# A change to a kernel

A Trainium2 kernel in raw Bass. Each change is traced through the code before it is run; then its result is given, and at the end why.

## The inputs

From the reference program:

~~~python
D_MODEL = 1024
BATCH = 1
SEQ = 256
DEPTH = 1
N_HEADS_ATTN = 8
HEAD_DIM = 64
D_ATTN = N_HEADS_ATTN * HEAD_DIM
Q_BLOCK = 128
D_SSM = D_MODEL // 2
SSM_GROUP = 16
N_SSM_GROUPS = D_SSM // SSM_GROUP
SSM_STATE = 64
DT_MIN = 1e-3
DT_MAX = 1e-1
N_EXPERT_GROUPS = 4
EXPERTS_PER_GROUP = 8
N_EXPERTS = N_EXPERT_GROUPS * EXPERTS_PER_GROUP
TOP_K = 2
D_EXPERT = D_MODEL // 4
D_IN_PROJ = 3 * D_ATTN + N_HEADS_ATTN + D_SSM + 2 * D_MODEL
EPS = 1e-6
NEG_INF = -1e30
DEPTH_2 = 2
N_MIXERS = 2
MEM_LEN = 256
MEM_HEADS = 4
MEM_WIDTH = MEM_HEADS * HEAD_DIM
MIX_WIDTH = D_MODEL - MEM_WIDTH
CONV_WIDTH = 31
MOBA_HEADS = MIX_WIDTH // HEAD_DIM
MOBA_BLOCK = 256
MOBA_TOPK = 3
Q_CHUNK = 64
N_GROUPS = 4
EXPERT_TOPK = 2
D_EXPERT_2 = 512
LN_EPS = 1e-5
DEEPNORM_ALPHA = (2 * DEPTH_2) ** 0.25
DEEPNORM_BETA = (8 * DEPTH_2) ** -0.25
N_CONV_LAYERS = (DEPTH_2 + 1) // 2
N_MOBA_LAYERS = DEPTH_2 // 2
_drawn_inputs = setup_inputs
def setup_inputs(seed=0):
    out = dict(first_inputs(seed))
    for name, value in second_inputs(seed + 1).items():
        if name != "x":
            out[name + "_2"] = value
    return out
def setup_inputs(seed=0):
    import zlib
    import numpy as np
    out = dict(_drawn_inputs(seed))
    spreads = {}
    factors = {'norm_mix_g': 3.116,
     'q_norm_g': 8.0,
     'k_norm_g': 5.363,
     'ssm_A_re': 64.0,
     'ssm_B_re': 3.074,
     'ssm_C_re': 2.871,
     'b_router_group': 12.714,
     'b_router_expert': 14.719,
     'conv_dw_b_2': 5.36,
     'conv_ln_g_2': 74.06,
     'conv_ln_b_2': 71.112,
     'b_rg_2': 7.703,
     'b_re_2': 21.683,
     'norm_ffn_g': 3.304}
    for name, (base, spread) in spreads.items():
        noise = np.random.default_rng([zlib.crc32(name.encode()), seed]).standard_normal(out[name].shape)
        drawn = base * np.exp(spread * noise) if base else spread * noise
        out[name] = __import__('jax').numpy.asarray(drawn.astype(out[name].dtype))
    for name, factor in factors.items():
        out[name] = (out[name] * factor).astype(out[name].dtype)
    return out
~~~

## The kernel

This version passes the check below. Parts that the changes do not touch are left out, as marked.

~~~python
from contextlib import ExitStack
import numpy as np
import concourse.bass as bass
from concourse import mybir
ALU = mybir.AluOpType
ACT = mybir.ActivationFunctionType
AX = mybir.AxisListType
F32 = mybir.dt.float32
I32 = mybir.dt.int32
P = 128
D = 1024
KD = D // P
T = 256
TH = T // P
HD = 64
NE, NG, EPG = 32, 4, 8
NR = NG + NE
TOP_K = 2
GROUP = {"e1": 4, "e2": 2, "e3": 2}
CAPS = {e: P // x for e, x in GROUP.items()}
STEPS = {e: NE // x for e, x in GROUP.items()}
# ... lines 22 to 25 left out
BLOCK = 32
NJ = 16
NQ = 4
HALF_T = 128
LEVELS = 7
SIGMOID_AT = 8
SHARED = 5
KEYS_AT, VALUES_AT = 2, 3
TAPS = 31
# ... lines 35 to 42 stand in the diff
NBUF1 = 4
ALPHA = (2 * 2) ** 0.25
MASKED = -1e30
TWO_PI_HI = 6.28125
TWO_PI_LO = 2 * np.pi - 6.28125
ROUND = 1.5 * 2 ** 23
SIN_MAX = 3.1415925
VEC = {}
_n = 0
for _name, _w in (("mix_g", KD), ("qg", 1), ("kg", 1), ("a_re", NJ), ("a_im", NJ), ("log_dt", NJ),
                  ("d_skip", NQ), ("dw_b", MT), ("ln_g", MT), ("ln_b", MT), ("dw_w", MT * TAPS),
# ... lines 54 to 56 left out
NVEC = _n
# ... lines 58 to 62 left out
FIRST_LOADS = {"e1": (0, 1, 2, 3, 4, 5, 6, 7, 8, 9, 10, 11), "e2": (3, 4, 5, 0, 2, 1), "e3": (1, 2, 3, 4, 0, 5)}
# ... lines 64 to 67 left out
def _build(ctx, nc, ins, out):
    def sb(name, shape, dt=F32):
        return ctx.enter_context(nc.sbuf_tensor(name, shape, dt))
    sems = {}
    def flag(name):
        if name not in sems:
            sems[name] = ctx.enter_context(nc.semaphore(name))
        return sems[name]
    ring = sb("ring", [P, NSLOT, SLOT])
    ring_flat = ring[:, :, :].rearrange("p s n -> p (s n)")
    x_sb = sb("x_sb", [P, TH, D])
    xT = sb("xT", [P, KD, T])
    ident = sb("ident", [P, P])
    ones_row = sb("ones", [P, 2 * P])
    ones = ones_row[:, 0:P]
    before = sb("before", [P, P])
    mask = sb("mask", [P, TH, T])
    no_sum = sb("no_sum", [P, 512], mybir.dt.bfloat16)
    col_id = sb("col_id", [P, NIDS])
    vec = sb("vec", [P, NVEC])
    rows = sb("rows", [P, 2, D])
    head_sel = rows[:, 0, :].rearrange("p (h t) -> p h t", h=8)
    nF = sb("nF", [P, T])
    mem_k = sb("mem_k", [P, 2, T])
    mem_v = sb("mem_v", [P, TH, 256])
    wr = sb("wr", [P, KD, NR])
    brow = sb("brow", [P, 8 + 3 * NR])
    small = sb("small", [P, 256])
    ovf = sb("ovf", [P, 2 * NOVF + 2], I32)
    split = sb("split", [P, NE // 2], I32)
    slot_id = sb("slot_id", [P, 2, P])
    group_in = sb("group_in", [P, TH, NG])
    expert_in = sb("expert_in", [P, TH, NE])
    arena = sb("arena", [P, 15360])
    def at(off, *dims):
        n = int(np.prod(dims))
        a = arena[:, off:off + n]
        if len(dims) == 1:
            return a
        names = "abcd"[:len(dims)]
        return a.rearrange(f"p ({' '.join(names)}) -> p {' '.join(names)}",
                           **{c: d for c, d in zip(names[:-1], dims[:-1])})
    V = lambda name: vec[:, VEC[name][0]:VEC[name][1]]
# ... lines 111 to 115 left out
    mixedT = at(4096, KD, T)
# ... lines 117 to 125 left out
    b_rows = ring[:, 4, 0:1024].rearrange("p (c q s) -> p c q s", c=2, q=NQ)
    c_cols = ring[:, 4, 1024:2048].rearrange("p (c j n) -> p c j n", c=2, j=NJ)
    P_buf = rows[:, :, :].rearrange("p a (b t) -> p (a b) t", b=4)
    PT_buf = sb("PT_buf", [P, 2, T])
    gatez = at(0, MT, T)
    hpad = at(2048, MT, PAD + T)
    conv = at(3840, MT, T)
    sq = at(5376, MT, T)
# ... lines 134 to 140 stand in the diff
    qz3m = at(6144, 4, T)
    xh = at(0, TH, D)
    S = at(2048, 2, TH, P)
    Sw = at(2560, 2, TH, P)
    SwT = at(3072, T)
    xg = at(3328, 2, KD, P)
    sg = at(5376, 512)
    hT = at(5888, 4, P)
# ... lines 149 to 158 left out
    w_memv = at(10880, KD, 256)
    gain = rows[:, 0, :]
    mem_tok = at(9216, TH, D)
    memT = at(13312, KD, T)
    wf = sb("wf", [P, KD, 8])
    e_tab = sb("e_tab", [P, LEVELS + 1, 2, NJ])
    ssm_s = sb("ssm_s", [P, 16, NJ])
# ... lines 166 to 201 left out
    psum = ctx.enter_context(nc.psum_tensor("psum", [P, 8, 512], F32))
    bank_full = [flag(f"bank_full{b}") for b in range(8)]
    bank_free = [flag(f"bank_free{b}") for b in range(8)]
    plan, uses = {}, [0] * 8
    def use(name, bank):
        plan[name] = (bank, uses[bank])
# ... lines 208 to 255 left out
        use((name + "rank",), 7)
    plan_moe("e1")
    before_moe = {"e1": list(uses)}
    use(("memk",), 5)
    use(("memv",), 6)
    plan_turn("x2T", 4)
    use(("qm2",), 4)
# ... lines 263 to 269 stand in the diff
    for n in range(4):
        use(("res2", n), 2 + n)
    plan_moe("e2")
    before_moe["e2"] = list(uses)
    plan_turn("x3T", 4)
    use2("qm3")
    for th in range(TH):
# ... lines 277 to 289 left out
    def open_bank(pe, *name):
        b, m = plan[name]
        if m:
            pe.wait_ge(bank_free[b], m)
        return b
    def close_bank(ins, *name):
        ins.then_inc(bank_full[plan[name][0]], 1)
    def full(eng, *name):
        b, m = plan[name]
        eng.wait_ge(bank_full[b], m + 1)
        return psum[:, b, :]
    def read_out(ins, *name):
        ins.then_inc(bank_free[plan[name][0]], 1)
    def evacuated(eng, *name):
        b, m = plan[name]
# ... lines 305 to 311 left out
    for n in range(3):
        last_use[f"c{n}"] = ("conv", 2 * n + 1)
# ... lines 314 to 318 left out
    for part, (names, width) in enumerate(zip(STREAM, (3, NSLOT, NSLOT))):
        for n, c in enumerate(names):
            s = PLACES[part][n % width]
# ... lines 322 to 331 left out
    def load_chunk(sp, c):
        s, _, prior = where[c]
# ... lines 334 to 340 left out
    def chunk(pe, c, inner):
        s, before_, _ = where[c]
        pe.wait_ge(loaded[2 * s], 16 * (before_ + 1))
        return ring[:, s, :].rearrange("p (k n) -> p k n", n=inner)
    def moe_slots(e, u):
        if e == "e1":
            return [(hs, 2, u) for hs in (6, 7, 8, 9, 10, 11, 0, 1, 4, 5, 2, 3)]
        return [(2 * w, 2, u) for w in range(6)]
# ... lines 349 to 355 stand in the diff
        "vec": ["x_ms", "h_tok", "ssm_adt", "ssm_angle", "ssm_powers2", "powers_im5", "powers_im6", "ssm_state0",
                "ssm_state1", "qk_ms", "f_abs", "qk_tok", "logf"] + [f"ssm_state{n}" for n in range(2, 2 * NQ)] + ["y_ssm", "x1_0", "x1_1", "x1_ms0", "e1_tok0", "x1_2", "x1_3", "x1_ms1", "e1_tok1a", "e1_tok"] + moe_steps("e1")
        + ["x2_0", "x2"] + [f"glu_in{n}" for n in range(MT)] + ["conv_done", "conv_off0", "conv_off2", "conv_off4", "conv_var"]
        + normed("ln21", "e2") + moe_steps("e2") + ["ln22_var0", "ln22_var1", "x3_0", "x3"] + normed("ln31", "e3") + moe_steps("e3")
        + ["ln32_var0", "ln32_var1", "x_final0", "x_final"],
# ... lines 361 to 367 stand in the diff
        assert milestones[who][said[who]] == name, (name, milestones[who][said[who]])
        said[who] += 1
        eng.sem_inc(finished[who], 1)
    def after(eng, who, name):
        eng.wait_ge(finished[who], milestones[who].index(name) + 1)
    per_step = {"S": 2, "gathA": 1, "gathB": 1, "xgA": 1, "xgB": 1, "silu": 1, "h": 1, "T": 1, "hT": 1, "Sw": 1, "SwT": 1,
                "down": 1, "outA": 1, "outB": 1, "scattered": 1}
    ahead = ("S", "gathA", "gathB", "xgA", "xgB")
    def before_layer(e, name):
        return sum(per_step[name] * (STEPS[x] + (name in ahead)) for x in GROUP if x < e)
    SEED = 1
    def moe_wait(eng, e, name, value):
        eng.wait_ge(flag("moe_" + name), value + (before_layer(e, name) + SEED))
    heads_before = {"at1": 0, "at2": 8, "at3m": 12, "at3": 16}
# ... lines 382 to 389 left out
    def _(sp):
        sp.dma_start(x_sb[:, :, :], ins["x"].rearrange("(h p) d -> p h d", p=P)).then_inc(flag("x_loaded"), 16)
        sp.dma_start(vec[:, :], ins["vec"]).then_inc(small_sem, 16)
# ... lines 393 to 395 left out
        for jj in range(4):
            r = slice(32 * jj, 32 * jj + 32)
            for c_ in range(2):
                own = ins["b_blk"][c_].rearrange("p (q j) s -> p q j s", q=NQ)[r, :, jj, :]
                sp.dma_start(b_rows[r, c_, :, :], own).then_inc(flag("b_loaded"), 16)
# ... lines 401 to 403 left out
        for part, e in enumerate(("e1", "e2", "e3")):
            if part == 0:
                full(sp, "y", NQ - 1)
            base = moe_used[e]
            X = GROUP[e]
            last = STEPS[e] // 2 - 1
            def load_group(u, step, i):
                for w, (hs, per, at_u) in enumerate(moe_slots(e, u)):
                    sp.wait_ge(used[hs], i * per + (base[hs] + at_u + SEED))
# ... lines 413 to 427 left out
            with sp.If(n > 0):
                with sp.Fori(0, n) as k:
                    for w, (hs, per, _) in enumerate(moe_slots(e, 0)):
                        expert = sp.value_load(ovf[0:1, bass.ds(k * X + (NOVF + w % X), 1)], min_val=0, max_val=NE - 1)
                        sp.wait_ge(used[hs], moe_used[e][hs] + STEPS[e] // 2 * per + SEED)
# ... lines 433 to 439 left out
        for th, name in enumerate(("x_final0", "x_final")):
            after(sp, "vec", name)
# ... lines 442 to 444 left out
    def _(po):
        made = flag("pool_made")
        n = [0]
        def step(ins_):
            n[0] += 1
            ins_.then_inc(made, 1)
            po.wait_ge(made, n[0])
        step(po.memset(ident[:, :], 0.0))
        step(po.affine_select(out=ident[:, :], in_=ident[:, :], compare_op=ALU.not_equal, fill=1.0, base=0,
                              pattern=[[-1, P]], channel_multiplier=1))
        finish(po, "pool", "ident")
        step(po.memset(no_sum[:, :], 0.0))
        finish(po, "pool", "no_sum")
        step(po.memset(ones_row[:, :], 1.0))
        step(po.memset(before[:, :], 1.0))
        step(po.affine_select(out=before[:, :], in_=before[:, :], compare_op=ALU.is_gt, fill=0.0, base=0,
                              pattern=[[1, P]], channel_multiplier=-1))
        step(po.memset(mask[:, :, :], 0.0))
        for h in range(TH):
            step(po.affine_select(out=mask[:, h, :], in_=mask[:, h, :], compare_op=ALU.is_ge, fill=MASKED,
                                  base=P * h, pattern=[[-1, T]], channel_multiplier=1))
        step(po.iota(col_id[:, :], pattern=[[1, NIDS]], base=0, channel_multiplier=0,
                     allow_small_or_imprecise_dtypes=True))
        for c0, first, width in ((0, 2 * BLOCK, BLOCK), (BLOCK, 3 * BLOCK, BLOCK), (2 * BLOCK, 0, 2 * BLOCK)):
            for x in range(2):
                step(po.iota(slot_id[:, x, c0:c0 + width], pattern=[[(1, -1)[x], width]], base=(first, P - 1 - first)[x],
                             channel_multiplier=0, allow_small_or_imprecise_dtypes=True))
        for a in (group_in, expert_in):
            step(po.memset(a[:, :, :], 1.0))
            step(po.memset(a[:, :, 0:1], 0.0))
        step(po.memset(rows[:, 0, :], 1.0))
        step(po.affine_select(out=head_sel, in_=head_sel, compare_op=ALU.is_equal, fill=0.0, base=0,
# ... lines 477 to 482 stand in the diff
        after(po, "vec", "ssm_powers2")
        pw = powers
        step(po.memset(pw[:, 0, :, 0:1], 1.0))
        step(po.memset(pw[:, 1, :, 0:1], 0.0))
        scratch = at(6144, 2, NJ * HALF_T // 2)
        for k in range(LEVELS):
            Lk = 1 << k
            er = e_pow(k, 0).unsqueeze(2).broadcast_to([P, NJ, Lk])
            ei = e_pow(k, 1).unsqueeze(2).broadcast_to([P, NJ, Lk])
# ... lines 492 to 494 left out
            if k > SHARED:
                after(po, "vec", f"powers_im{k - 1}")
            step(po.tensor_tensor(t1, pr, er, ALU.mult))
            step(po.tensor_tensor(t2, pi, ei, ALU.mult))
            step(po.tensor_tensor(pw[:, 0, :, Lk:2 * Lk], t1, t2, ALU.subtract))
            if k < SHARED:
                step(po.tensor_tensor(t1, pr, ei, ALU.mult))
                step(po.tensor_tensor(t2, pi, er, ALU.mult))
# ... lines 503 to 508 stand in the diff
        for name in per_step:
            pe.sem_inc(flag("moe_" + name), SEED)
        for s in used:
            pe.sem_inc(s, SEED)
        for e in ("e1", "e2", "e3"):
            pe.sem_inc(flag(e + "_ovf_pe"), OVF_PE)
        def turn_to_T(name, src, ready=None, which=range(4)):
            for n in which:
                th, kk = n // 2, n % 2
                if ready and ready[n]:
                    after(pe, "vec", ready[n])
                b = open_bank(pe, name, n)
                for k in range(4):
                    last = pe.transpose(psum[:, b, k * P:(k + 1) * P], src[:, th, (4 * kk + k) * P:(4 * kk + k + 1) * P], ident[:, :])
                close_bank(last, name, n)
# ... lines 524 to 526 left out
        def to_T(w, cols, name, rhs, K=KD):
            b = open_bank(pe, *name)
            for n, c in enumerate(cols):
                for k in range(K):
                    last = mm(psum[:, b, n * T:(n + 1) * T], w[:, k, c * P:(c + 1) * P], rhs[:, k, :],
                              start=(k == 0), stop=(k == K - 1))
            close_bank(last, *name)
        def to_tok(w, c0, c1, name, th, lhs, k0=0, K=KD, start=True, stop=True, close=True):
            b = open_bank(pe, *name) if start else plan[name][0]
            for k in range(K):
                last = mm(psum[:, b, 0:c1 - c0], lhs[:, k0 + k, th * P:(th + 1) * P], w[:, k, c0:c1],
                          start=(start and k == 0), stop=(stop and k == K - 1))
            if close:
                close_bank(last, *name)
            return last
        def attention(name, heads, qz, kT, v, causal, forget=False, between=iter(())):
            N = 2 * heads
            def unit(n):
                p, th, j = n // 4, n // 2 % 2, n % 2
                return 2 * p + j, th, (P if causal and th == 0 else T)
            nbuf, buf = buffers(name)
            LAG = nbuf - 1
            for n in range(N + LAG + 2):
                if n < N:
                    h, th, W = unit(n)
                    b = open_bank(pe, name, "score", n)
                    last = mm(psum[:, b, 0:W], qz[:, h, th * P:(th + 1) * P], kT(h)[:, 0:W], start=True, stop=not forget)
                    if forget:
                        last = mm(psum[:, b, 0:W], head_sel[:, h, :], nF[:, 0:W], start=False, stop=True)
                    close_bank(last, name, "score", n)
                for _ in range(2):
                    next(between, None)
                m = n - LAG - 2
                if m >= 0:
                    h, th, W = unit(m)
                    p = m // 4
                    evacuated(pe, name, "pt", m)
                    b = open_bank(pe, name, "pv", p) if m % 4 == 0 else plan[(name, "pv", p)][0]
                    for s in range(W // P):
                        last = mm(psum[(h % 2) * HD:(h % 2 + 1) * HD, b, th * P:(th + 1) * P], v(s, h),
                                  PT_buf[:, m % 2, s * P:(s + 1) * P], start=(s == 0), stop=(s == W // P - 1))
                    if m % 4 == 3:
                        close_bank(last, name, "pv", p)
                m = n - LAG
                if 0 <= m < N:
                    h, th, W = unit(m)
                    b = open_bank(pe, name, "pt", m)
                    attn_wait(pe, name, "probs", m + 1)
                    for s in range(W // P):
                        last = pe.transpose(psum[:, b, s * P:(s + 1) * P], P_buf[:, buf(m), s * P:(s + 1) * P], ident[:, :])
                    close_bank(last, name, "pt", m)
            for _ in between:
                pass
        def to_T_steps(w, cols, name, rhs, K=KD, at_once=1):
# ... lines 581 to 603 left out
        def moe(e, tok):
# ... lines 605 to 642 left out
            moe_wait(pe, e, "S", 1)
# ... lines 644 to 656 left out
            def step_(u, i, keys=False, values=False):
# ... lines 658 to 671 left out
                moe_wait(pe, e, "xgA", c(1))
                for g in range(2):
# ... lines 674 to 677 left out
                    if g == 0:
                        moe_wait(pe, e, "hT", c(0))
                    else:
                        moe_wait(pe, e, "SwT", c(0))
# ... lines 682 to 684 left out
                    for k in range(KD):
                        if g == 0 and k == 4:
                            moe_wait(pe, e, "xgB", c(1))
                        for n in blocks:
# ... lines 689 to 696 left out
                            if k == KD - 1 and (e == "e1" or n in (1, 3)):
                                last.then_inc(used[slots[X * g + (n if e == "e1" else n == 1)][0]], 1)
                moe_wait(pe, e, "S", c(4, 2))
                moe_wait(pe, e, "outA", c(0))
                gather(1 - u, 0)
                moe_wait(pe, e, "h", c(1))
# ... lines 703 to 705 left out
                moe_wait(pe, e, "outB", c(0))
# ... lines 707 to 710 left out
                moe_wait(pe, e, "hT", c(1))
# ... lines 712 to 714 left out
                for half in range(2):
                    moe_wait(pe, e, ("xgA", "xgB")[half], c(2))
                    for f in range(F):
                        for n in blocks:
# ... lines 719 to 726 left out
                            if half and f == F - 1 and (e == "e1" or n in (1, 3)):
                                last.then_inc(used[slots[2 * X + (n if e == "e1" else n == 1)][0]], 1)
                    if half == 0:
                        last.then_inc(flag("moe_down"), 1)
                moe_wait(pe, e, "SwT", c(1))
                moe_wait(pe, e, "outA", c(1))
                for half in range(2):
                    if half:
                        moe_wait(pe, e, "outB", c(1))
# ... lines 736 to 746 left out
            moe_wait(pe, e, "xgA", STEPS[e] + 1)
            moe_wait(pe, e, "xgB", STEPS[e] + 1)
# ... lines 749 to 791 left out
            moe_wait(pe, e, "scattered", STEPS[e])
# ... lines 793 to 838 left out
        last = mm(psum[0:8, b, 0:T], brow[0:1, 0:8], ones_row[0:1, :], start=False, stop=True)
# ... lines 840 to 869 left out
        def glu_and_ssm():
            for _ in range(4):
                yield
            pe.wait_ge(flag("gelu"), NQ)
            for n in range(2):
                yield from to_T_steps(chunk(pe, "glu", 512), (2 * n, 2 * n + 1), ("glu", n), yg, 4, 2)
            for _ in range(2 * (SIGMOID_AT + 3) - 12):
                yield
            after(pe, "vec", "y_ssm")
            for n in range(4):
                yield from to_T_steps(chunk(pe, "ps", D), (2 * n, 2 * n + 1), ("ps", n), y_ssm, 4, 2)
# ... lines 881 to 885 left out
        attention("at1", 8, qz1, lambda h: kT1[:, h // 2, :], lambda s, h: v_tok[:, s, h * HD:(h + 1) * HD], True, True,
                  between=glu_and_ssm())
# ... lines 888 to 894 left out
        residual("res1", ("wo0", "wo1"), mixedT, "e1", xh)
        moe("e1", xh)
        turn_to_T("x2T", x_sb, ("x2_0", None, "x2", None))
        wait_T("x2T")
        w = chunk(pe, "c3", 512)
        to_T(w, (0, 1), ("qm2",), xT)
        def conv_in(n):
            w = chunk(pe, f"c{n // 2}", 512)
            to_T(w, (2 * (n % 2), 2 * (n % 2) + 1), ("conv", n), xT)
        for n in range(MT):
            conv_in(n)
# ... lines 906 to 928 stand in the diff
        for k in range(MT):
            last = mm(psum[:, b, 0:T], ones[:, :], conv[:, k, :], start=(k == 0), stop=(k == MT - 1))
        close_bank(last, "mean")
        b = open_bank(pe, "var")
        for k in range(MT):
            if k % 2 == 0:
                pe.wait_ge(flag("conv_sq"), k // 2 + 1)
            last = mm(psum[:, b, 0:T], ones[:, :], sq[:, k, :], start=(k == 0), stop=(k == MT - 1))
        close_bank(last, "var")
        for p in range(2):
            evacuated(pe, "at2", "pv", p)
        w = [chunk(pe, c, D) for c in ("w2o0", "w2o1")]
        for ks in (range(MT, KD), range(MT)):
            for n in range(4):
# ... lines 943 to 945 left out
                b = open_bank(pe, "res2", n) if ks[0] else plan[("res2", n)][0]
                for k in ks:
                    if ks[0] == 0 and n == 0:
                        pe.wait_ge(flag("conv_out"), k + 1)
                    last = mm(psum[:, b, :], yT[:, k, th * P:(th + 1) * P], w[k // 4][:, k % 4, hf * 512:(hf + 1) * 512],
                              start=(k == MT), stop=(k == MT - 1))
                if ks[0] == 0:
                    close_bank(last, "res2", n)
# ... lines 954 to 963 left out
        def more_projections():
            yield from to_T_steps(chunk(pe, "m0", 512), (2, 3), ("mq", 1), xT)
            yield from to_T_steps(chunk(pe, "m1", 512), (0, 1), ("mq", 2), xT)
        attention("at3m", 4, qz3m, lambda h: mem_k[:, h // 2, :], lambda s, h: mem_v[:, s, h * HD:(h + 1) * HD], False,
                  between=more_projections())
# ... lines 969 to 1006 left out
        attention("at3", 12, qz3, lambda h: kT3[:, h // 2, :], lambda s, h: v3[:, s, h * HD:(h + 1) * HD], True,
                  between=first_outputs())
# ... lines 1009 to 1015 left out
    def _(ac):
        act = ac.activation
        chain = flag("act_chain")
        n_chain = [0]
        def step(ins_):
            n_chain[0] += 1
            ins_.then_inc(chain, 1)
            ac.wait_ge(chain, n_chain[0])
        def copy_out(name, dst, src):
            read_out(act(dst, src, ACT.Copy), *name)
        def attention(name, heads, out_T, hooks={}):
            N = 2 * heads
            def width(n):
                return P if name in ("at1", "at3") and n // 2 % 2 == 0 else T
            nbuf, buf = buffers(name)
            LAG = nbuf - 1
            for n in range(N + LAG + 2):
                if n in hooks:
                    hooks[n]()
                if n < N:
                    W = width(n)
                    attn_wait(ac, name, "logits", n + 1)
                    act(P_buf[:, buf(n), 0:W], P_buf[:, buf(n), 0:W], ACT.Exp, bias=nmax[:, buf(n):buf(n) + 1],
                        accum_out=psums[:, buf(n):buf(n) + 1]).then_inc(flag("attn_exp"), 1)
                m = n - LAG
                if 0 <= m < N:
                    W = width(m)
                    src = full(ac, name, "pt", m)
                    copy_out((name, "pt", m), PT_buf[:, m % 2, 0:W], src[:, 0:W])
                m = n - LAG - 2
                if m >= 0 and m % 4 == 3:
                    p = m // 4
                    src = full(ac, name, "pv", p)
                    copy_out((name, "pv", p), out_T[:, p, :], src[:, 0:T])
        def moe(e):
# ... lines 1051 to 1053 left out
            def gathered(par):
                act(xg[:, par, 0:4, :], psum[:, 4, :].rearrange("p (k c) -> p k c", k=4), ACT.Copy).then_inc(flag("moe_xgA"), 1)
# ... lines 1056 to 1067 left out
            moe_wait(ac, e, "gathA", 1)
            gathered(0)
            def step_(u, i):
# ... lines 1071 to 1075 left out
                moe_wait(ac, e, "gathA", c(2))
                gathered(1 - u)
                moe_wait(ac, e, "T", c(1))
                act(hT[:, 0:F, :], psum[:, 5, 0:FW].rearrange("p (f c) -> p f c", f=F), ACT.Copy).then_inc(flag("moe_hT"), 1)
                moe_wait(ac, e, "down", c(1))
                act(og[:, 0:512], psum[:, 4, :], ACT.Copy).then_inc(flag("moe_outA"), 1)
# ... lines 1082 to 1104 left out
        def take_T(name, which=(1, 3)):
# ... lines 1106 to 1130 left out
        step(act(f_e, f_abs, ACT.Exp, scale=-1.0))
        step(act(f_l, f_e, ACT.Ln, bias=1.0))
# ... lines 1133 to 1136 left out
        after(ac, "pool", "zeros")
        for th in range(TH):
            src = full(ac, "qT", th).rearrange("p (j t) -> p j t", j=4)
            d = qz1[:, :, th * P:(th + 1) * P].rearrange("p (j o) t -> p j o t", o=2)
            for o in range(2):
                r = slice(o * HD, (o + 1) * HD)
                last = act(d[r, :, o, :], src[r], ACT.Copy, scale=q_gain[r])
                if o == 0:
                    step(last)
            read_out(last, "qT", th)
        for th in range(TH):
            src = full(ac, "kT", th).rearrange("p (j t) -> p j t", j=4)
            copy = act(kT1[:, :, th * P:(th + 1) * P], src, ACT.Copy, scale=V("kg"))
            read_out(copy, "kT", th)
        src = full(ac, "F")
        copy_out(("F",), Ft, src[:, 0:16].rearrange("p (a h) -> p a h", a=2))
        def take_gate(n):
            src = full(ac, "gate", n)
            read_out(act(gates[:, 2 * n:2 * n + 2, :], src.rearrange("p (a t) -> p a t", a=2), ACT.Sigmoid), "gate", n)
# ... lines 1156 to 1160 left out
        def glu_gates():
            for n in range(2):
                src = full(ac, "glu", n)
                read_out(act(y_ssm[:, 2 * n:2 * n + 2, :], src.rearrange("p (a t) -> p a t", a=2), ACT.Sigmoid), "glu", n)
        attention("at1", 8, ya, {SIGMOID_AT: glu_gates})
        ac.dma_start(gain, ins["rows"][0:1, :].partition_broadcast(P)).then_inc(flag("gain_loaded"), 16)
        ac.dma_start(mem_tok, ins["mem"].rearrange("(h p) d -> p h d", p=P)).then_inc(flag("mem_loaded"), 16)
        for th in range(TH):
            for hf in range(2):
                n = 2 * th + hf
                after(ac, "vec", f"x1_{n}")
                step(act(junk[:, 0:512], x_sb[:, th, hf * 512:(hf + 1) * 512], ACT.Square, accum_out=half_ms[:, n:n + 1]))
            finish(ac, "act", f"x1_sq{th}")
            after(ac, "vec", f"x1_ms{th}")
            step(act(rms_r[:, th:th + 1], rms_r[:, th:th + 1], ACT.Sqrt, scale=1.0 / D))
            finish(ac, "act", f"x1_rms{th}")
            take_T("e1xT", (2 * th + 1,))
        moe("e1")
        def load_rows(a):
# ... lines 1180 to 1207 stand in the diff
        after(ac, "vec", "conv_var")
        step(act(stat[:, 1, :], stat[:, 1, :], ACT.Sqrt))
        finish(ac, "act", "conv_std")
        for n in range(MT):
            ac.wait_ge(flag("conv_norm"), n + 1)
            act(yT[:, n, :], conv[:, n, :], ACT.Silu, bias=V("ln_b")[:, n:n + 1], scale=V("ln_g")[:, n:n + 1]).then_inc(flag("conv_out"), 1)
        def layer_norm(name, e=None):
            for th in range(TH):
                after(ac, "vec", name + f"_var{th}")
                step(act(ln_r[:, th:th + 1], ln_r[:, th:th + 1], ACT.Sqrt))
                finish(ac, "act", name + f"_std{th}")
# ... lines 1219 to 1221 left out
        after(ac, "vec", "e2_tok")
# ... lines 1223 to 1229 left out
        attention("at3m", 4, yT[:, MT:KD, :])
# ... lines 1231 to 1236 left out
        attention("at3", 12, yT[:, 0:MT, :])
        load_rows(5)
        layer_norm("ln31", "e3")
        after(ac, "vec", "e3_tok")
# ... lines 1241 to 1244 left out
    def _(ve):
        chain = flag("vec_chain")
        n_chain = [0]
        tt, ts, stt = ve.tensor_tensor, ve.tensor_scalar, ve.scalar_tensor_tensor
        def step(ins_):
            n_chain[0] += 1
            ins_.then_inc(chain, 1)
            ve.wait_ge(chain, n_chain[0])
        def counted(ins_):
            n_chain[0] += 1
            ins_.then_inc(chain, 1)
            return n_chain[0]
        def tell(name):
            finish(ve, "vec", name)
# ... lines 1259 to 1264 left out
        def take_T(name, scale=None, which=range(4)):
# ... lines 1266 to 1275 left out
        def split_heads(name, dst, src, j0, s1, s2=None):
# ... lines 1277 to 1285 left out
        def attention(name, heads, op, scalar, causal, hooks={}):
            N = 2 * heads
            def unit(n):
                p, th, j = n // 4, n // 2 % 2, n % 2
                return 2 * p + j, th, (P if causal and th == 0 else T)
            nbuf, buf = buffers(name)
            for n in range(N + 2):
                if n in hooks:
                    hooks[n]()
                if n < N:
                    h, th, W = unit(n)
                    src = full(ve, name, "score", n)[:, 0:W]
                    if n >= nbuf:
                        full(ve, name, "pt", n - nbuf)
                    dst = P_buf[:, buf(n), 0:W]
                    if causal:
                        ins_ = stt(out=dst, in0=src, scalar=scalar(h, th), in1=mask[:, th, 0:W], op0=op, op1=ALU.add)
                    else:
                        ins_ = ts(dst, src, scalar(h, th), None, op)
                    read_out(ins_, name, "score", n)
                m = n - 2
                if m >= 0:
                    attn_wait(ve, name, "exp", m + 1)
                    inverted = counted(ve.reciprocal(precip[:, buf(m):buf(m) + 1], psums[:, buf(m):buf(m) + 1]))
                if n < N:
                    evacuated(ve, name, "score", n)
                    ve.tensor_reduce(nmax[:, buf(n):buf(n) + 1], dst, AX.X, ALU.max, negate=True).then_inc(flag("attn_logits"), 1)
                if m >= 0:
                    Wm = unit(m)[2]
                    ve.wait_ge(chain, inverted)
                    ts(P_buf[:, buf(m), 0:Wm], P_buf[:, buf(m), 0:Wm], precip[:, buf(m):buf(m) + 1], None, ALU.mult).then_inc(flag("attn_probs"), 1)
# ... lines 1317 to 1339 left out
        def residual_norm(name, ln, a, e):
            ve.wait_ge(flag(f"rows{a}"), 32)
# ... lines 1342 to 1381 left out
        def moe_sum(e, alpha, normed):
            moe_wait(ve, e, "scattered", STEPS[e])
# ... lines 1384 to 1393 left out
        def layer_norm(name, a, results):
            ve.wait_ge(flag(f"rows{a}"), 32)
# ... lines 1396 to 1400 left out
        def split_pairs():
# ... lines 1402 to 1408 left out
            ve.wait_ge(chain, n)
            step(ve.tensor_copy(split[:, :], r_choice))
        def moe(e):
# ... lines 1412 to 1452 left out
            own = rank[:, :, 0:NE]
# ... lines 1454 to 1458 left out
            def places(par, j):
                if e == "e1":
                    s4 = S[:, par, :, :].rearrange("p h (x c) -> p h x c", x=X)
                    ids = col_id[:, 0:CAP].unsqueeze(1).unsqueeze(1).broadcast_to([P, TH, X, CAP])
                    tt(s4, ids, over(rank[:, :, bass.ds(j * X, X)], P, TH, X, CAP), ALU.is_equal).then_inc(flag("moe_S"), 1)
                else:
                    made = flag(e + "_hits")
                    ids = slot_id[:, :, :].unsqueeze(1).broadcast_to([P, TH, 2, P])
                    tt(hits, ids, over(slot[:, :, bass.ds(j * 2, 2)], P, TH, 2, P), ALU.is_equal).then_inc(made, 1)
                    ve.wait_ge(made, j * 2 + 1)
                    tt(S[:, par, :, :], hits[:, :, 0, :], hits[:, :, 1, :], ALU.add).then_inc(flag("moe_S"), 1)
            def shares_of(par, j):
                if e == "e1":
                    s4, sw4 = (a[:, par, :, :].rearrange("p h (x c) -> p h x c", x=X) for a in (S, Sw))
                    moe_wait(ve, e, "S", j * 2 + 1)
                    tt(sw4, s4, over(wcomb[:, :, bass.ds(j * X, X)], P, TH, X, CAP), ALU.mult).then_inc(flag("moe_S"), 1)
                else:
                    made = flag(e + "_hits")
                    tt(shares, hits, over(wcomb[:, :, bass.ds(j * 2, 2)], P, TH, 2, P), ALU.mult).then_inc(made, 1)
# ... lines 1478 to 1494 left out
            moe_wait(ve, e, "gathB", 1)
            gathered(0)
            def step_(u, n, i):
# ... lines 1498 to 1501 left out
                moe_wait(ve, e, "silu", n + 1)
                tt(hh[:, 0:FW], sg[:, 0:FW], psum[:, 6, 0:FW], ALU.mult).then_inc(flag("moe_h"), 1)
                moe_wait(ve, e, "gathB", n + 2)
                gathered(1 - u)
                moe_wait(ve, e, "Sw", n + 1)
# ... lines 1507 to 1522 left out
            step(ts(r_extra, r_extra, float(CAP), None, ALU.mult))
# ... lines 1524 to 1527 left out
            step(stt(out=first_slot, in0=col_id[:, 0:I], scalar=float(CAP), in1=first_slot, op0=ALU.mult, op1=ALU.subtract))
            step(ts(first_slot, first_slot, r_caps[:, 0:1], -float(T), ALU.add, ALU.add))
            step(tt(there, r_pos[:, NE - 1:NE].broadcast_to([P, I]), col_id[:, 0:I], ALU.is_gt))
            step(tt(first_slot, first_slot, there, ALU.mult))
            step(ts(first_slot, first_slot, float(T), None, ALU.add))
            step(tt(expert, expert, there, ALU.mult))
            first = there.rearrange("p (a b) -> p a b", b=X)[:, :, 0]
            step(ve.tensor_reduce(r_list[:, 2 * NOVF:2 * NOVF + 1], first, AX.X, ALU.add))
            if I < NOVF:
                for n0 in (0, NOVF):
                    step(ve.memset(r_list[:, n0 + I:n0 + NOVF], 0.0))
# ... lines 1539 to 1544 stand in the diff
                        read_out(ve.tensor_copy(mem_v[:, :, :], src.rearrange("p (a t) -> p a t", a=2)), "memv")
                    step_(n % 2, n, n // 2)
            else:
                with ve.Fori(0, last) as i:
                    step_(1, i * 2 + 1, i)
                    step_(0, i * 2 + 2, i + 1)
                step_(1, STEPS[e] - 1, last)
            ovp, ovv = flag(e + "_ovf_pe"), flag(e + "_ovf_vec")
            n = ve.value_load(ovf[0:1, 2 * NOVF:2 * NOVF + 1], min_val=0, max_val=ITEMS[e] // X)
            with ve.If(n > 0):
                moe_wait(ve, e, "scattered", STEPS[e])
                with ve.Fori(0, n) as k_:
                    ve.wait_ge(ovp, k_ * OVF_PE + OVF_PE)
                    for x in range(X):
                        item = ve.value_load(ovf[0:1, bass.ds(k_ * X + x, 1)], min_val=0, max_val=T)
                        expert = ve.value_load(ovf[0:1, bass.ds(k_ * X + (NOVF + x), 1)], min_val=0, max_val=NE - 1)
                        s3, sw3 = (a[:, 0, :, x * CAP:(x + 1) * CAP] for a in (S, Sw))
                        rank_x, w_x = (a[:, :, bass.ds(expert, 1)].broadcast_to([P, TH, CAP]) for a in (rank, wcomb))
                        tt(s3, rows_over(col_id[:, bass.ds(item, CAP)], TH), rank_x, ALU.is_equal).then_inc(ovv, 1)
# ... lines 1564 to 1578 left out
        step(ts(rms_r, rms_ms, 1.0 / D, 1e-6, ALU.mult, ALU.add))
        tell("x_ms")
        after(ve, "act", "x_rms")
        step(ve.reciprocal(rms_r, rms_r))
        for th in range(TH):
            step(ts(h_tok[:, th, :], x_sb[:, th, :], rms_r[:, th:th + 1], None, ALU.mult))
        tell("h_tok")
# ... lines 1586 to 1592 left out
        step(stt(out=sc(7), in0=sc(6), scalar=-TWO_PI_HI, in1=s_th, op0=ALU.mult, op1=ALU.add))
        step(stt(out=sc(7), in0=sc(6), scalar=-TWO_PI_LO, in1=sc(7), op0=ALU.mult, op1=ALU.add))
        step(ts(sc(5), sc(7), SIN_MAX, -SIN_MAX, ALU.min, ALU.max))
        step(stt(out=sc(6), in0=sc(5), scalar=-1.0, in1=sc(5), op0=ALU.mult, op1=ALU.min))
# ... lines 1597 to 1600 left out
        for k in range(LEVELS):
# ... lines 1602 to 1604 left out
            ve.wait_ge(chain, n)
# ... lines 1606 to 1627 left out
        for c_ in range(2):
# ... lines 1629 to 1636 left out
            ve.wait_ge(chain, n)
# ... lines 1638 to 1648 left out
        def ssm_states(q):
# ... lines 1650 to 1655 left out
            for half in range(2):
# ... lines 1657 to 1659 left out
                n0 = counted(tt(zs[:, 0, :, :], s_t, b_in[:, 1, :, :], ALU.mult))
# ... lines 1661 to 1663 left out
                ve.wait_ge(chain, n0)
                counted(tt(w_[:, 0, :, :], tmp[:, 0, :, :], zs[:, 0, :, :], ALU.add))
                ve.wait_ge(chain, n1)
# ... lines 1667 to 1675 left out
                ve.wait_ge(chain, n)
                counted(tt(tmp, c_both, zs, ALU.mult))
                n0 = counted(tt(w_[:, 0, :, :], s_t, zs[:, 1, :, :], ALU.mult))
                n1 = counted(tt(w_[:, 1, :, :], s_t, zs[:, 0, :, :], ALU.mult))
                ve.wait_ge(chain, n0)
                counted(tt(w_[:, 0, :, :], tmp[:, 0, :, :], w_[:, 0, :, :], ALU.subtract))
                ve.wait_ge(chain, n1)
# ... lines 1683 to 1706 left out
        src = full(ve, "f")
        read_out(ve.tensor_copy(f_raw, src[0:8, 0:T]), "f")
        evacuated(ve, "f")
        step(stt(out=f_abs, in0=f_raw, scalar=-1.0, in1=f_raw, op0=ALU.mult, op1=ALU.max))
# ... lines 1711 to 1718 left out
        step(stt(out=f_log, in0=f_raw, scalar=0.0, in1=f_l, op0=ALU.min, op1=ALU.subtract))
# ... lines 1720 to 1731 left out
        def ssm_gated():
# ... lines 1733 to 1735 left out
            tell("y_ssm")
        def take_ps(n):
            src = full(ve, "ps", n).rearrange("p (a t) -> p a t", a=2)
            read_out(tt(mixedT[:, 2 * n:2 * n + 2, :], src, gates[:, 8 + 2 * n:10 + 2 * n, :], ALU.mult), "ps", n)
# ... lines 1740 to 1744 left out
        attention("at1", 8, ALU.add, lambda h, th: Ft[:, th, h:h + 1], True, hooks)
        for n in range(2, 4):
            take_ps(n)
        for n in range(4):
            src = full(ve, "pa", n).rearrange("p (a t) -> p a t", a=2)
            read_out(tt(mix_tmp, src, gates[:, 2 * n:2 * n + 2, :], ALU.mult), "pa", n)
# ... lines 1751 to 1756 left out
        moe("e1")
        moe_sum("e1", 1.0, None)
        take_T("x2T")
        ve.memset(hpad[:, :, 0:PAD], 0.0)
        step(ve.memset(qz2, 0.0))
        src = full(ve, "qm2").rearrange("p (a t) -> p a t", a=2)
        split_heads(("qm2",), qz2, src, 0, None)
        tap = flag("conv_tap")
        dw = V("dw_w")
        def glu_in(n):
            after(ve, "act", f"conv_gate{n}")
            src = full(ve, "conv", n)
# ... lines 1769 to 1792 stand in the diff
        read_out(ts(stat[:, 0, :], src[:, 0:T], 1.0 / MIX, None, ALU.mult), "mean")
        evacuated(ve, "mean")
        for n in range(0, MT, 2):
            step(tt(conv[:, n:n + 2, :], conv[:, n:n + 2, :], rows_over(stat[:, 0, :], 2), ALU.subtract))
            tell(f"conv_off{n}")
        src = full(ve, "var")
        read_out(ts(stat[:, 1, :], src[:, 0:T], 1.0 / MIX, 1e-5, ALU.mult, ALU.add), "var")
        evacuated(ve, "var")
        tell("conv_var")
        after(ve, "act", "conv_std")
        step(ve.reciprocal(stat[:, 1, :], stat[:, 1, :]))
        for n in range(MT):
            tt(conv[:, n, :], conv[:, n, :], stat[:, 1, :], ALU.mult).then_inc(flag("conv_norm"), 1)
# ... lines 1806 to 1811 left out
        src = full(ve, "qm3").rearrange("p (a t) -> p a t", a=2)
# ... lines 1813 to 1818 left out
        attention("at3m", 4, ALU.mult, lambda h, th: HD ** -0.5, False)
        take_queries(1)
        take_queries(2)
        attention("at3", 12, ALU.mult, lambda h, th: HD ** -0.5, True)
# ... lines 1823 to 1826 left out
def _tiles(w, c0, c1, slot=True):
    w = w[:, c0:c1]
    k = w.shape[0] // P
    w = w.reshape(k, P, c1 - c0).transpose(1, 0, 2)
    if k * (c1 - c0) < SLOT:
        out = np.zeros((P, SLOT), np.float32)
        if k == KD:
            out.reshape(P, KD, 512)[:, :, :c1 - c0] = w
# ... lines 1835 to 1841 left out
def _layout(a):
# ... lines 1843 to 1853 left out
    for n in range(3):
        cols = [cw[:, c + P * (2 * n + m):c + P * (2 * n + m + 1)] for m in range(2) for c in (0, MIX)]
# ... lines 1856 to 1886 left out
    rows = [a["norm_ffn_g"][0]]
# ... lines 1888 to 1907 left out
~~~

## The check

Each version is built for the chip and then run in the instruction-level simulator with its race detector on. The run must end, and the outputs must be finite and agree with the reference within bounds. A version can fail by a data race, a semaphore race, a deadlock, NaN or inf, wrong values, a read of memory that it has not written, or a refusal by the build. The simulator fills memory that was never written with NaN and refuses most reads of bytes that still belong to an earlier tile. The race detector takes semaphore waits and drains, with what follows from them, as order. Queue order serves between TensorE's matmuls and transposes, except in the row-tile case below; on another engine it does not order a compute instruction's write after an earlier compute instruction's read, whatever the distance. It also counts as data races, when nothing orders them, two engines on one PSUM bank and 32-partition quadrant, reads included; two matmuls from different row tiles of one tiling mode into one bank and quadrant; and two Pool instructions in which different Q7 cores both read or both write the same 16 partitions, the cores being counted from each operand's start partition. A wait on an engine's compute instruction covers its earlier compute instructions. Most reads of SBUF or PSUM bytes last written under another tensor's name are refused, padding included.

## Change 1, to the kernel above

~~~diff
--- before.py
+++ after.py
@@ -35,8 +35,10 @@
 MIX = 768
 MT = MIX // P
 PAD = TAPS - 1
-TAP_STEP = 6
-VEC_TILES = 4
+VEC_TILES = 2
+STACK = 4
+WINDOWS = (TAPS + STACK) // STACK
+SPAN = T + STACK * (WINDOWS - 1)
 SLOT = 4096
 NSLOT = 6
 NBUF = 6
@@ -134,7 +136,13 @@
     stat = at(6912, 4, T)
     qz2 = at(8192, 4, T)
     yT = at(9216, KD, T)
-    diag = at(11264, TAPS, P)
+    tap_w = at(11264, MT - VEC_TILES, STACK, WINDOWS, BLOCK)
+    tap_id = sb("tap_id", [P, BLOCK])
+    tap_col = sb("tap_col", [P, MT - VEC_TILES, STACK, WINDOWS])
+    spans = [at(5376, 9, SPAN), at(9216, 5, SPAN), at(1536, 1, SPAN), rows[:, 1, 512:512 + SPAN].rearrange("p (a n) -> p a n", a=1)]
+    span_at = [a[:, n, :] for a in spans for n in range(a.shape[1])]
+    def stacked(n, m):
+        return span_at[(n - VEC_TILES) * STACK + m]
     qz3 = at(0, 12, T)
     kT3 = at(3072, MT, T)
     v3 = at(4608, TH, MIX)
@@ -263,7 +271,7 @@
     for n in range(MT):
         use(("conv", n), (0, 1, 2, 3, 6, 7)[n])
     plan_attention("at2", 4)
-    for n in range(VEC_TILES, MT):
+    for n in range(VEC_TILES, MT, 2):
         use2("depthwise", n)
     use2("mean")
     use2("var")
@@ -349,7 +357,7 @@
     def moe_view(e, hs):
         return ring[:, hs // 2, (hs % 2) * 2048:(hs % 2) * 2048 + (2 if e == "e1" else 4) * 1024]
     def moe_steps(e):
-        return [e + n for n in ("_sel", "_gd", "_d21", "_split", "_items")]
+        return [e + n for n in ("_sel", "_gd", "_d21", "_split", "_items") + (("_tap_col",) if e == "e1" else ())]
     def normed(ln, e):
         return [ln + "_var0", e + "_tok0", ln + "_var1", e + "_tok1a", e + "_tok"]
     milestones = {
@@ -361,7 +369,7 @@
         "act": ["x_sq", "x_rms", "ssm_dt", "ssm_mag", "ssm_sin", "qk_rms", "f_ln", "x1_sq0", "x1_rms0", "x1_sq1", "x1_rms1", "e1_ge", "e1_p2"]
         + [f"conv_gate{n}" for n in range(MT)] + ["conv_std", "ln21_std0", "ln21_std1", "e2_ge", "e2_p2", "ln22_std0", "ln22_std1",
                                                   "ln31_std0", "ln31_std1", "e3_ge", "e3_p2", "ln32_std0", "ln32_std1"],
-        "pool": ["ident", "no_sum", "masks", "zeros", "powers_low", "powers_re5", "powers_re6"]}
+        "pool": ["ident", "no_sum", "masks", "tap_id", "zeros", "powers_low", "powers_re5", "powers_re6", "tap_w", "spans"]}
     finished = {who: flag(who + "_finished") for who in milestones}
     said = {who: 0 for who in milestones}
     def finish(eng, who, name):
@@ -477,6 +485,11 @@
                               pattern=[[-1, 8], [0, P]], channel_multiplier=1))
         step(po.memset(nF[:, :], 0.0))
         finish(po, "pool", "masks")
+        step(po.memset(tap_id[:, :], 0.0))
+        for g in range(STACK):
+            step(po.affine_select(out=tap_id[:, :], in_=tap_id[:, :], compare_op=ALU.not_equal, fill=1.0, base=-g * BLOCK,
+                                  pattern=[[-1, BLOCK]], channel_multiplier=1))
+        finish(po, "pool", "tap_id")
         step(po.memset(ring[:, 4, 1024:2048], 0.0))
         step(po.memset(qz1, 0.0))
         finish(po, "pool", "zeros")
@@ -503,6 +516,19 @@
                 step(po.tensor_tensor(pw[:, 1, :, Lk:2 * Lk], t1, t2, ALU.add))
             if k >= SHARED - 1:
                 finish(po, "pool", "powers_low" if k < SHARED else f"powers_re{k}")
+        after(po, "vec", "e1_tap_col")
+        full(po, "memv")
+        for tile in range(MT - VEC_TILES):
+            step(po.tensor_tensor(tap_w[:, tile, :, :, :].rearrange("p m k c -> p (m k) c"),
+                                  tap_id[:, :].unsqueeze(1).broadcast_to([P, STACK * WINDOWS, BLOCK]),
+                                  tap_col[:, tile, :, :].rearrange("p m k -> p (m k)").unsqueeze(2).broadcast_to([P, STACK * WINDOWS, BLOCK]),
+                                  ALU.mult))
+        finish(po, "pool", "tap_w")
+        moe_wait(po, "e1", "scattered", STEPS["e1"])
+        for a in spans:
+            for cols in (slice(0, PAD), slice(SPAN - STACK, SPAN)):
+                step(po.memset(a[:, :, cols], 0.0))
+        finish(po, "pool", "spans")
     @block.tensor
     def _(pe):
         mm = pe.matmul
@@ -906,23 +932,21 @@
         evacuated(pe, "qm2")
         evacuated(pe, "memk")
         evacuated(pe, "memv")
-        def depthwise(n):
-            after(pe, "vec", f"glu_in{n}")
-            b = open_bank(pe, "depthwise", n)
-            for k in range(TAPS):
-                pe.wait_ge(flag("diag_made"), (n - VEC_TILES) * TAPS + k + 1)
-                last = mm(psum[:, b, 0:T], diag[:, k, :], hpad[:, n, k:k + T], start=(k == 0), stop=(k == TAPS - 1))
-                if k == TAPS - 1:
-                    close_bank(last, "depthwise", n)
-                elif n < MT - 1:
-                    last.then_inc(flag("diag_used"), 1)
-                yield
+        def depthwise():
+            after(pe, "pool", "tap_w")
+            for n in range(VEC_TILES, MT):
+                pe.wait_ge(flag("stacked"), (n - VEC_TILES + 1) * STACK * STACK)
+                b = plan[("depthwise", n - 1)][0] if n % 2 else open_bank(pe, "depthwise", n)
+                for k in range(WINDOWS):
+                    for m in range(STACK):
+                        last = mm(psum[m * BLOCK:(m + 1) * BLOCK, b, n % 2 * T:(n % 2 + 1) * T], tap_w[:, n - VEC_TILES, m, k, :],
+                                  stacked(n, m)[:, k * STACK:k * STACK + T], start=(k == 0), stop=(k == WINDOWS - 1))
+                    if n % 2 and k == WINDOWS - 1:
+                        close_bank(last, "depthwise", n - 1)
+                    yield
         attention("at2", 4, qz2, lambda h: mem_k[:, h // 2, :], lambda s, h: mem_v[:, s, h * HD:(h + 1) * HD], False,
-                  between=depthwise(VEC_TILES))
-        for n in range(VEC_TILES + 1, MT):
-            for _ in depthwise(n):
-                pass
-        for n in range(VEC_TILES, MT):
+                  between=depthwise())
+        for n in range(VEC_TILES, MT, 2):
             evacuated(pe, "depthwise", n)
         after(pe, "vec", "conv_done")
         b = open_bank(pe, "mean")
@@ -1180,28 +1204,30 @@
             for r in range(2):
                 ac.dma_start(rows[:, r, :], ins["rows"][a + r:a + r + 1, :].partition_broadcast(P)).then_inc(flag(f"rows{a}"), 16)
         take_T("x2T")
-        def make_diag(n, k):
-            w = V("dw_w")[:, n * TAPS + k:n * TAPS + k + 1]
-            act(diag[:, k, :], ident[:, :], ACT.Copy, scale=w).then_inc(flag("diag_made"), 1)
-        for k in range(TAPS):
-            make_diag(VEC_TILES, k)
-        for n in range(MT):
+        def stack_taps(n, which):
+            after(ac, "vec", f"glu_in{n}")
+            for m in which:
+                for g in range(STACK):
+                    width = min(T, SPAN - PAD + g)
+                    act(stacked(n, m)[g * BLOCK:(g + 1) * BLOCK, PAD - g:PAD - g + width],
+                        hpad[m * BLOCK:(m + 1) * BLOCK, n, PAD:PAD + width], ACT.Copy).then_inc(flag("stacked"), 1)
+        def conv_gate(n):
             full(ac, "conv", n)
             step(act(gatez[:, n, :], psum[:, plan[("conv", n)][0], T:2 * T], ACT.Sigmoid))
             finish(ac, "act", f"conv_gate{n}")
-        attention("at2", 4, yT[:, MT:KD, :])
+        for n in range(VEC_TILES + 1):
+            conv_gate(n)
+        after(ac, "pool", "spans")
+        for n in range(VEC_TILES, MT - 1):
+            conv_gate(n + 1)
+            stack_taps(n, range(STACK))
+        attention("at2", 4, yT[:, MT:KD, :], {2 * m: lambda m=m: stack_taps(MT - 1, (m,)) for m in range(STACK)})
         load_rows(1)
-        for n in range(VEC_TILES, MT):
-            if n > VEC_TILES:
-                for k in range(TAPS):
-                    if k < TAPS - 1:
-                        ac.wait_ge(flag("diag_used"), (n - VEC_TILES - 1) * (TAPS - 1) + k + 1)
-                    else:
-                        full(ac, "depthwise", n - 1)
-                    make_diag(n, k)
-        for n in range(VEC_TILES, MT):
+        for n in range(VEC_TILES, MT, 2):
             src = full(ac, "depthwise", n)
-            read_out(act(conv[:, n, :], src[:, 0:T], ACT.Identity, bias=V("dw_b")[:, n:n + 1]), "depthwise", n)
+            for x in range(2):
+                last = act(conv[:, n + x, :], src[:, x * T:(x + 1) * T], ACT.Identity, bias=V("dw_b")[:, n + x:n + x + 1])
+            read_out(last, "depthwise", n)
         for n in range(0, MT, 2):
             after(ac, "vec", f"conv_off{n}")
             act(sq[:, n:n + 2, :], conv[:, n:n + 2, :], ACT.Square).then_inc(flag("conv_sq"), 1)
@@ -1539,6 +1565,14 @@
             step(ve.tensor_copy(ovf[:, 0:2 * NOVF + 1], r_list[:, 0:2 * NOVF + 1]))
             tell(e + "_items")
             if e == "e1":
+                taps = V("dw_w").rearrange("p (n k) -> p n k", n=MT)
+                step(ve.memset(tap_col[:, :, :, :], 0.0))
+                for g in range(STACK):
+                    for m in range(STACK):
+                        own = taps[m * BLOCK:(m + 1) * BLOCK, VEC_TILES:MT, g:TAPS:STACK]
+                        last_ = counted(ve.tensor_copy(tap_col[g * BLOCK:(g + 1) * BLOCK, :, m, 0:own.shape[2]], own))
+                ve.wait_ge(chain, last_)
+                tell("e1_tap_col")
                 for n in range(1, STEPS[e]):
                     if n == VALUES_AT:
                         src = full(ve, "memv")
@@ -1769,24 +1803,19 @@
             read_out(tt(hpad[:, n, PAD:PAD + T], src[:, 0:T], gatez[:, n, :], ALU.mult), "conv", n)
             evacuated(ve, "conv", n)
             tell(f"glu_in{n}")
-        def depthwise(n0):
-            taps_before = n0 * TAPS
-            for n in (n0, n0 + 1):
-                ts(conv[:, n, :], hpad[:, n, 0:T], dw[:, n * TAPS:n * TAPS + 1], V("dw_b")[:, n:n + 1], ALU.mult, ALU.add).then_inc(tap, 1)
-            with ve.Fori(0, PAD // TAP_STEP) as i:
-                for d in range(TAP_STEP):
-                    for n in (n0, n0 + 1):
-                        ve.wait_ge(tap, i * (2 * TAP_STEP) + (taps_before + 2 * d + n - n0 + 1))
-                        stt(out=conv[:, n, :], in0=hpad[:, n, bass.ds(i * TAP_STEP + (d + 1), T)],
-                            scalar=dw[:, bass.ds(i * TAP_STEP + (d + 1 + n * TAPS), 1)],
-                            in1=conv[:, n, :], op0=ALU.mult, op1=ALU.add).then_inc(tap, 1)
-        glu_in(0)
-        glu_in(1)
-        depthwise(0)
-        for n in range(2, MT):
+        for n in range(VEC_TILES):
             glu_in(n)
+        for k in range(TAPS):
+            if k % 7 == 0 and k:
+                glu_in(VEC_TILES + k // 7 - 1)
+            for n in range(VEC_TILES):
+                w = dw[:, n * TAPS + k:n * TAPS + k + 1]
+                if k:
+                    ve.wait_ge(tap, VEC_TILES * (k - 1) + n + 1)
+                    stt(out=conv[:, n, :], in0=hpad[:, n, k:k + T], scalar=w, in1=conv[:, n, :], op0=ALU.mult, op1=ALU.add).then_inc(tap, 1)
+                else:
+                    ts(conv[:, n, :], hpad[:, n, 0:T], w, V("dw_b")[:, n:n + 1], ALU.mult, ALU.add).then_inc(tap, 1)
         attention("at2", 4, ALU.mult, lambda h, th: HD ** -0.5, False)
-        depthwise(2)
         ve.wait_ge(tap, VEC_TILES * TAPS)
         tell("conv_done")
         src = full(ve, "mean")
~~~

### Trace

1. The diff in order.
- Constants: VEC_TILES=2, STACK=4, WINDOWS=(31+4)//4=8, SPAN=256+4*7=284.
- Buffers: `diag` becomes `tap_w`, arena 11264..15360. New tensors are `tap_id` and `tap_col`. Sixteen spans lie in arena 5376..7932, 9216..10636 and 1536..1820, and in `rows[:, 1, 512:796]`.
- Plan: `depthwise` takes a bank use for n=2 and n=4 only, two tiles per bank.
- Milestones: `e1_tap_col` (vec); `tap_id`, `tap_w`, `spans` (pool).
- Pool: builds `tap_id`, later `tap_w`, then zeroes the span edges.
- TensorE: `depthwise()` is one generator run inside `at2`, with outputs on 32-partition quadrants.
- ScalarE: `stack_taps`, `conv_gate`, `at2` with hooks, then `load_rows(1)`, then the evacuation.
- VectorE: fills `tap_col` in `e1`; the tap loop covers tiles 0 and 1 with `glu_in` interleaved.

2. Shapes. `tap_w` is 4*4*8*32=4096 floats, ending at 15360, the arena's size. The span list gives 9+5+1+1=16 entries, and `(n - VEC_TILES) * STACK + m` runs 0..15. The last, n=5 and m=3, is the `rows` span. The two new tensors add 128 and 512 bytes per partition, which is small.

3. Do the stacked taps give the convolution? Row group g must hold `hpad[c+g]` at column c. `stack_taps` writes from column 30-g, source column 30, width min(256, 254+g): 254, 255, 256, 256. For g=0 this fills 30..284; for g=3 it fills 27..283. Memsets zero 0:30 and 280:284, so column 283 of g=3 is zero. The largest read is 28+255=283. `taps[..., g:TAPS:STACK]` has 8, 8, 8 and 7 entries, and the memset of `tap_col` zeroes the missing tap 31. Each `affine_select` sets the diagonal p-32g-c=0. The arithmetic closes.

4. Are the new operands legal? Single-input copies move one quadrant to another on VectorE and ScalarE, starting at 0, 32, 64 or 96. `tap_w[:, tile, m, k, :]` is a [128,32] stationary operand; the output at `m * BLOCK` selects a column tile. Per the Trainium skill's PSUM page, different column tiles may access one bank; the row tile is the same for all. Does n=3's `start` spoil n=2? It clears bits over bank and quadrant, but n=2's groups are complete by then, and data is not cleared. This closes.

5. Who writes `tap_w` first, and over what? Pool waits `after(po, "vec", "e1_tap_col")` and `full(po, "memv")`. The latter means the memory projection's matmuls have ended, so `memT` (13312..15360) and `w_memv` (10880..12928) are free. Whether anything else lies at 12928..13312 is in left-out lines 149 to 158. TensorE reads after `after(pe, "pool", "tap_w")`.

6. Span edges. Pool waits `moe_wait(po, "e1", "scattered", STEPS["e1"])`, then writes into old `sg` (5376) and `xh` (1536..1820). An overflow loop can run after that same count: VectorE waits the same value inside `with ve.If(n > 0)`. If it runs and uses these buffers, nothing printed orders Pool after it. Whether n exceeds 0 depends on the data, and most of the loop is left out, so this remains only possible.

7. Does `at2` deadlock? ScalarE does gates 0..2, waits `spans`, gate 3, stack 2, gate 4, stack 3, gate 5, stack 4. VectorE reaches `glu_in` 2..5 at k=7, 14, 21, 28, each needing only its gate. ScalarE hooks at n=0, 2, 4, 6 finish tile 5's stacking. TensorE waits `stacked` 16, 32, 48, 64 at windows 0, 8, 16, 24; window 24 is reached in iteration 12. ScalarE at iteration 6 needs `pt` 1, issued in TensorE's iteration 6. No cycle in printed lines. The banks that `use2` picks are left out, so whether `open_bank` for depthwise 4 can wait on `at2` is not settled.

8. Is the `rows` span clear of the softmax buffers? `P_buf` views `rows` as eight pieces of 256 columns; `rows[:, 1, 512:796]` is piece 6 and the start of piece 7. With NBUF=6 and pieces 0..5, it is clear; the body of `buffers` is left out.

9. Who next writes that span? ScalarE's `load_rows(1)` issues `ac.dma_start(rows[:, r, :], ...)` for r=0 and 1, all 1024 columns, directly after `attention("at2", ...)`. Its printed body is a loop of DMAs with no wait. Are TensorE's reads of `stacked(5, 3)` over by then?
The generator has 4*8=32 windows. For `at2`, N=8; with NBUF=6, LAG=5 and the loop has 15 iterations. Each calls `next(between, None)` twice: 30 windows, 0..29. Windows 30 and 31 (n=5, k=6 and 7) are drained by `for _ in between: pass` after the loop. For each, m=3 reads the `rows` span, at columns 512+24 and 512+28 onward.

10. What does ScalarE wait on before the DMA? Its last `at2` wait is `full(ac, name, "pv", 1)`. TensorE closes that group in iteration 14 at m=7, by `if m % 4 == 3: close_bank(last, name, "pv", p)`, after that iteration's two windows. Windows 30 and 31 are issued later. A wait on the pv matmul covers earlier TensorE instructions only. The first ScalarE wait covering the tail is `full(ac, "depthwise", n)` with n=4, below `load_rows(1)`.
So the DMA's write and the last matmuls' reads are unordered. The Trainium skill's DMA page says waits are made by the issuing sequencer before dispatch; none exists here. A smaller nbuf leaves more windows in the tail. Reaching 32 windows inside the loop needs nbuf of at least 7, above NBUF.

11. Remaining places. `sq` (5376..6912) is written after `conv_off`, and `stat` (6912..7936) after `full(ve, "mean")`. The mean matmuls follow the depthwise ones on TensorE, so span reads have ended. `yT[:, MT:KD, :]` starts at 10752, above 10636; `yT[:, 0:MT, :]` is written after `conv_norm`. VectorE's tap count reaches 62 = `VEC_TILES * TAPS`. These close.

12. Forecast. The first firm fault is step 10: `load_rows(1)` overwrites `rows[:, 1, 512:796]` with no order after windows 30 and 31. It follows on every schedule from the iteration count. Step 6 adds a possible race of the same kind. The unseen bank choice of step 7 leaves a smaller chance of a deadlock. The expected result is a data race.

Verdict before the run: it fails with a data race (chance of passing: 8 in 100).

### Result

The version failed with a data race.

~~~text
RaceCondition: Single-core race (core 0)
WRITE(rows) without proper synchronization with prior op READ(rows) which is PE instruction #1768, but this WRITE is only synchronized with PE instructions through #1764. The current op is SDMA packets on HWDGE queue of Activation (qActDynamicHW) engines 0,1,2,3,4,5,6,7,8,9,10,11,12,13,14,15 (#6 on engine 0).
Prior Instruction I-3646 :  PE Matmult out=[dt.float32@psum_set+393984:[[4096, 32], [1, 256]]] in=[dt.float32@rows_set+1560:[[2048, 128], [1, 256]], dt.float32@arena_set+15296:[[15360, 128], [1, 32]]] start_tensor_calc=False stop_tensor_calc=False tile_size=(128, 32) tile_position=(0, 96) 
Current Instruction I-6370 : ACT DMACopy out=[dt.float32@rows_set+1024:[[2048, 128], [1, 1024]]] in=[dt.float32@in_rows_set+2048:[[0, 128], [1, 1024]]] queue=qActDynamicHW mode=Copy oob_is_err=True cce_op=AluOpType.bypass single_packet=False ant_dge_precooked=True  update:S[rows1]+=16
~~~

## Trying a fix

Steps 9 and 10 found this. The READ, PE instruction #1768, uses the span in `rows`; the WRITE is ordered only through #1764. `load_rows(1)` must follow `full(ac, "depthwise", 4)`, the first printed ScalarE wait that covers window 31, so it moves below the evacuation loop.

~~~diff
--- before.py
+++ after.py
@@ -1223,5 +1223,4 @@
             stack_taps(n, range(STACK))
         attention("at2", 4, yT[:, MT:KD, :], {2 * m: lambda m=m: stack_taps(MT - 1, (m,)) for m in range(STACK)})
-        load_rows(1)
         for n in range(VEC_TILES, MT, 2):
             src = full(ac, "depthwise", n)
@@ -1229,4 +1228,5 @@
                 last = act(conv[:, n + x, :], src[:, x * T:(x + 1) * T], ACT.Identity, bias=V("dw_b")[:, n + x:n + x + 1])
             read_out(last, "depthwise", n)
+        load_rows(1)
         for n in range(0, MT, 2):
             after(ac, "vec", f"conv_off{n}")
~~~

The bank holding tiles 4 and 5 is closed by window 31's last matmul, so the wait inside the loop covers every read of the `rows` span before either DMA is issued. No count or space changes, and the printed depthwise work does not wait for `rows1`, so no cycle appears. What remains is a fault hidden behind the first one, in the mean, variance or later layers, or wrong values from the stacked taps. Chance of passing: 87 in 100.

The patched version passed the check.

The pass confirms the order that the moved call supplies; the patched version was not run on a chip. It cures the fault: the wait on the bank closed by the last window now stands ahead of both DMAs. All of the change stays. Given up is the row load's overlap with that tail and its place ahead of the evacuation copies; `full(ac, "depthwise", MT - 2)` just before the old call would also supply the order.

## Why change 1 failed

The deciding rule shows in the message: a DMA's write is ordered only after those of another engine's reads that the waits ahead of it cover. Here they reach no further than the pv close, which comes before the generator's tail.

Before change 1 the call stood in the same place, but no printed matmul read a `rows` span after the pv close. A chip has no order either and could read the newly loaded row instead of the shifted copies of `hpad`; not run.

The trace in hindsight. The forecast of a data race was right, and steps 9 and 10, which decided it, hold.

Steps 7, 8 and 9 took the buffer count as NBUF=6 although `buffers` is left out; the failing read fits that count. The possible deadlock of step 7 did not occur in the patched version, which keeps that code. The possible overflow race of step 6 also stands unchanged there; it raised nothing in that run. Steps 5 and 7 also rested on left-out lines, 149 to 158 and the banks `use2` picks.

To carry over. When matmuls interleaved into an attention loop read a borrowed buffer, count the windows left for after the loop, and check that the next write into that buffer is ordered after the last of them that reads it, not only after the loop's own final result.
